# A change to a kernel

A Trainium2 kernel in raw Bass. Each change is traced through the code before it is run; then its result is given, and at the end why.

## The inputs

From the reference program:

~~~python
D_MODEL = 1024
BATCH = 1
SEQ = 512
DEPTH = 1
CTX_LEN = 256
GRID_W = 64
HEAD_DIM = 128
N_Q_HEADS = D_MODEL // HEAD_DIM
N_KV_HEADS = N_Q_HEADS // 4
GQA_GROUP = N_Q_HEADS // N_KV_HEADS
ROPE_AXIS_DIM = HEAD_DIM // 2
ROPE_THETA = 10000.0
Q_BLOCK = 128
CONV_DIM = D_MODEL
CONV_WIDTH = 31
PEER_HEADS = 8
PEER_N_KEYS = 128
PEER_EXPERTS = PEER_N_KEYS * PEER_N_KEYS
PEER_TOPK = 16
PEER_KEY_DIM = 256
PEER_HALF = PEER_KEY_DIM // 2
PEER_CHUNK = 128
N_MOD = 6
EPS = 1e-6
Q_W = N_Q_HEADS * HEAD_DIM
KV_W = N_KV_HEADS * HEAD_DIM
IN_SPLITS = (Q_W, Q_W + KV_W, Q_W + 2 * KV_W, Q_W + 2 * KV_W + 2 * CONV_DIM, Q_W + 2 * KV_W + 2 * CONV_DIM + D_MODEL)
IN_W = IN_SPLITS[-1] + D_MODEL
N_MIXERS = 4
HEAD_DIM_2 = 64
N_Q_HEADS_2 = D_MODEL // HEAD_DIM_2
N_KV_HEADS_2 = 4
GQA_GROUP_2 = N_Q_HEADS_2 // N_KV_HEADS_2
ATTN_Q_DIM = N_Q_HEADS_2 * HEAD_DIM_2
ATTN_KV_DIM = N_KV_HEADS_2 * HEAD_DIM_2
ATTN_IN_DIM = ATTN_Q_DIM + 2 * ATTN_KV_DIM
SWA_WINDOW = 128
def setup_inputs(seed=0):
    out = dict(first_inputs(seed))
    for name, value in second_inputs(seed + 1).items():
        if name != "x":
            out[name + "_2"] = value
    return out
def setup_inputs(seed=0):
    import zlib
    import numpy as np
    out = dict(_drawn_inputs(seed))
    spreads = {}
    factors = {'ctx': 4.949,
     'b_mod': 3.969,
     'norm1_g': 2.966,
     'q_norm_g': 8.0,
     'k_norm_g': 8.0,
     'conv_b': 8.0,
     'conv_ln_g': 3.062,
     'conv_ln_b': 8.0,
     'norm_mix_2': 5.83,
     'norm_ffn_2': 4.054,
     'swa_sinks_2': 30.808}
    for name, (base, spread) in spreads.items():
        noise = np.random.default_rng([zlib.crc32(name.encode()), seed]).standard_normal(out[name].shape)
        drawn = base * np.exp(spread * noise) if base else spread * noise
        out[name] = __import__('jax').numpy.asarray(drawn.astype(out[name].dtype))
    for name, factor in factors.items():
        out[name] = (out[name] * factor).astype(out[name].dtype)
    return out
~~~

## The kernel

This version passes the check below. Parts that the changes do not touch are left out, as marked.

~~~python
from contextlib import ExitStack
import concourse.bass as bass
from concourse import mybir
F32 = mybir.dt.float32
F32R = mybir.dt.float32r
BF16 = mybir.dt.bfloat16
U32 = mybir.dt.uint32
ACT = mybir.ActivationFunctionType
ALU = mybir.AluOpType
AX = mybir.AxisListType
P = 128
D = 1024
KT = D // P
T = 512
TT = T // P
# ... lines 16 to 24 left out
TOPK = 16
NK = 128
# ... lines 27 to 31 left out
RAW_SLOTS = 4
MOD1 = 2 * KT
MOD2A = 3 * KT
MOD_RING = RAW_SLOTS
U = MOD1
KV = U + 2 * KT
# ... lines 38 to 43 left out
EU = WQ + HP
EV = EU + NK
SW = EV + NK
# ... lines 47 to 51 left out
RAW = RAW_SLOTS
# ... lines 53 to 57 left out
DT = TT - 1
ND = DT * P
# ... lines 60 to 63 left out
SMALL = {}
# ... lines 65 to 83 left out
assert A_ROWS + 4 * RAW_SLOTS * P - 2 * P <= ARENA
# ... lines 85 to 95 left out
A_XEND = A_X + 4608
assert A_XEND <= ARENA
A_S = 0
A_V1 = 8192
A_I1 = A_V1 + 64 * TOPK
A_BS = A_I1 + 64 * TOPK
A_IJ = A_BS + 32 * TOPK
A_TK = A_IJ + 64 * TOPK
A_KEYS = A_TK + 2304
A_QK = 16384
A_OFF = A_QK + 2 * T
# ... lines 107 to 114 stand in the diff
A_K2 = A_Q2 + 8 * T
A_V2 = A_K2 + 2 * T
A_DIST = A_V2 + TT * 2 * P
A_S2 = A_DIST + 2 * 256
A_PT2 = A_S2 + 3 * 1024
A_FF = 0
A_R1 = A_FF + FT * T
assert A_R1 >= A_PT2 + 2 * 512
def build(nc, panels, mod2_d, small, xT_d, ctxT_d, rope_d, keys_d, dist_d, w_d, ge_d, out):
    with ExitStack() as ctx:
        def sb(name, shape, dt=F32):
            return ctx.enter_context(nc.sbuf_tensor(name, shape, dt))
        def sem(name):
            return ctx.enter_context(nc.semaphore(name))
        x = sb("x", [P, KT, T])
        raw = sb("raw", [P, RAW, D])
# ... lines 131 to 142 left out
        token = sb("token", [P, TT + 1])
# ... lines 144 to 147 left out
        ar = sb("ar", [P, ARENA])
        ps = ctx.enter_context(nc.psum_tensor("ps", [P, 8, T], F32))
        def area(at, *dims):
            n = 1
            for d in dims:
                n *= d
            v = ar[:, at:at + n]
            if len(dims) == 2:
                v = v.rearrange("p (a b) -> p a b", a=dims[0])
            elif len(dims) == 3:
                v = v.rearrange("p (a b c) -> p a b c", a=dims[0], b=dims[1])
            return v
        def col(name, i=0, n=1):
            at = SMALL[name][0] + i
            return sm[:, at:at + n]
        ident, ones, perm = col("ident", 0, P), col("ones", 0, P), col("perm", 0, P)
        f32 = lambda ap: ap.bitcast(F32)
        def sems(names):
            return [sem(n) for n in names.split()]
        landed = [sem(f"landed{i}") for i in range(RAW)]
        hi_ready = sem("hi_ready")
        lo_ready = sem("lo_ready")
        used = sem("used")
        bank_done = sem("bank_done")
        bank_free = sem("bank_free")
        small_in, x_in, ctx_in, rope_in, keys_in, dist_in, out_written = sems(
            "small_in x_in ctx_in rope_in keys_in dist_in out_written")
        mod_in = [sem(f"mod_in{i}") for i in range(3)]
        mod2_in = [sem(f"mod2_in{i}") for i in range(4)]
# ... lines 177 to 179 left out
        x_ready = sem("x_ready")
        gate_ready, pair_done, co_mul = sems("gate_ready pair_done co_mul")
        pad_ready = sem("pad_ready")
        tap_done = [sem(f"tap{t}_done") for t in range(KT)]
        ksq, kstat, krt, krstd, kn, krot, kcos, ksin, k_done = sems("ksq kstat krt krstd kn krot kcos ksin k_done")
        qn_ready, qsq, qstat, qrt, qrec, qscale = sems("qn_ready qsq qstat qrt qrec qscale")
        v_feat_ready, v_turned, v_done = sems("v_feat_ready v_turned v_done")
        sc_ready, top_ready, mx_ready, p_ready, rs_ready, pn_ready, pt_ready, pt_done, pv_ready, ohi_ready, o_ready = sems(
            "sc_ready top_ready mx_ready p_ready rs_ready pn_ready pt_ready pt_done pv_ready ohi_ready o_ready")
        cv_sum, cv_mu, cv_xc, cv_sq, cv_used, cv_rt, cv_rstd, cv_t, cv_act, cv_hi, cv_ready = sems(
            "cv_sum cv_mu cv_xc cv_sq cv_used cv_rt cv_rstd cv_t cv_act cv_hi cv_ready")
        mhi_ready, m_ready = sems("mhi_ready m_ready")
        qk_ready, s_ready, s_done, soft_d, soft_e, picks, pick_ready = sems(
            "qk_ready s_ready s_done soft_d soft_e picks pick_ready")
        zeros_ready, zero_out = sems("zeros_ready zero_out")
        scattered = [sem(f"scattered{t}") for t in range(DT)]
        vrow_in = [sem(f"vrow_in{i}") for i in range(VS)]
# ... lines 197 to 203 stand in the diff
            "sc2 bias2 mx2 nmx2 e2 snk2 den2 rec2 pn2 pt2 ptc2 pv2 ohi2 o2")
        gs_ready, up_ready, act_done, dhi_ready, dlo_ready, y2_done, out_done = sems("gs_ready up_ready act_done dhi_ready dlo_ready y2_done out_done")
        g_pad = area(A_G, KT, GW)
        conv = area(A_CONV, KT, T)
        kT = area(A_K, NKV, S1)
        v_tok = area(A_V, ST, 2 * P)
        qT = area(A_Q, NH, T)
        v_feat = area(A_VF, NKV, S1)
        q_scale = tiny[:, 16:16 + NH * TT]
        x_ctx = area(A_XCTX, KT, CTX)
        rstd_c = area(A_XCTX + KT * CTX, CTX)
        mod_rows = area(A_ROWS, (4 * RAW - 2) * P)
        sq_ctx = area(A_MOD + RAW * D, KT, CTX)
        mod_panels = area(A_MOD, MOD1 - MOD_RING, D)
        fold1 = g_pad[:, 3, PAD:PAD + T].rearrange("p (s c n) -> p s c n", s=2, c=2)
        mod_groups = ((0, raw[:, :, :], 4), (KT, mod_panels[:, 4:8, :], 4), (6, mod_panels[:, 2:4, :], 2),
                      (KT + 4, mod_panels[:, 8:12, :], 4))
        row_used = (4, 8, 10, 14)
        mod2_ring = area(A_MOD2, RAW, D)
# ... lines 223 to 228 left out
        probT = area(A_PT, 2, ST, P)
        merged = area(A_M, KT, T)
        scores = area(A_S, 64, NK)
        v1, i1 = area(A_V1, 64, TOPK), area(A_I1, 64, TOPK)
        best = area(A_BS, 32, TOPK)
        ij = area(A_IJ, 2, 32 * TOPK)
        keys = area(A_KEYS, HP, P)
        q_key = area(A_QK, 2, T)
        offs, vals = area(A_OFF, T).bitcast(U32), area(A_VAL, T)
        ge_slot = area(A_GE, 4, T)
        v_rows = area(A_VROW, VS, D)
# ... lines 240 to 246 stand in the diff
        v2_feat_sb = area(A_S2, 2, T)
        dist = area(A_DIST, 2, 256)
        s2 = area(A_S2, 3, 1024)
        p2T = area(A_PT2, 2, 512)
        hid = area(A_FF, FT, T)
        rstd1 = area(A_R1, T)
        gain3, root3 = gs1, gs1c
        def mod2_bank(n):
            return 7 if n < KT or n >= MOD2A else 6
        def z_slot(n):
            return KT - 1 if n == NK - 1 else n % 4
        def r_of(g):
            return g - U if g < EV else g - U - NK
        ROUNDS = 1 + (MOD_RING - MOD1) // RAW
        block = ctx.enter_context(nc.Block())
        @block.sync
        def _(sp):
            sp.dma_start(sm[:, :], small).then_inc(small_in, 16)
            def load(g, u):
                sp.dma_start(raw[:, u, :], panels[g]).then_inc(landed[u], 16)
            def load_dyn(i, g0, u):
                sp.wait_ge(lo_ready, i * 4 + (g0 + u - RAW + 1 - U))
                send(i, g0, u)
            def send(i, g0, u):
                sp.dma_start(raw[:, (g0 + u) % RAW, :],
                             panels[bass.ds(i * 4 + (g0 + u), 1)].rearrange("a p n -> (a p) n")).then_inc(landed[(g0 + u) % RAW], 16)
            for u in range(RAW):
                load(u, u)
            def load_mod(h):
                at = slice(MOD_RING + h * RAW, MOD_RING + (h + 1) * RAW)
                sp.dma_start(mod_panels[:, h * RAW:(h + 1) * RAW, :], panels[at].rearrange("a p n -> p a n")).then_inc(mod_in[h], 16)
            load_mod(1)
            sp.dma_start(x[:, :, :], xT_d).then_inc(x_in, 16)
            load_mod(0)
            load_mod(2)
            sp.dma_start(x_ctx, ctxT_d).then_inc(ctx_in, 16)
            for u in range(RAW):
                sp.wait_ge(used, u + 1)
                load(U + u, u)
            with sp.Fori(0, (KV - U - RAW) // 4) as i:
                for u in range(4):
                    load_dyn(i, U + RAW, u)
            for u in range(RAW):
                load_dyn(0, KV, u)
            sp.wait_ge(h_ready, 2 * KT)
            sp.dma_start(area(A_COS, 2, T), rope_d).then_inc(rope_in, 16)
            with sp.Fori(1, (AO + RAW - KV) // 4) as i:
                for u in range(4):
                    load_dyn(i, KV, u)
# ... lines 296 to 302 stand in the diff
                    load_dyn(i, KV, u)
            def load_mod2(n, slot):
                sp.dma_start(mod2_ring[:, slot, :], mod2_d[bass.ds(n, 1)].rearrange("a p n -> (a p) n")).then_inc(mod2_in[slot], 16)
            sp.wait_ge(o_ready, NH + 2)
            for n in range(RAW):
                load_mod2(n, n)
            def next_mod2(pair):
                sp.wait_ge(folds2, (pair - 1) * KT)
                for n in range(2 * pair, 2 * pair + 2):
                    load_mod2(n, n % RAW)
            pair_at = {3: 2, 4: 3, 8: 4, 9: 5, 11: 6, 12: 7, 13: 8, 14: 9, 19: 10, 20: 11, 21: 12, 22: 13, 23: 14, 24: 15}
            for n in range(2 * KT + 4):
                load_dyn(0, GC + RAW + n, 0)
                if n in pair_at:
                    next_mod2(pair_at[n])
            for u in range(4):
                load_dyn(0, WQ, u)
                if 2 * KT + 4 + u in pair_at:
                    next_mod2(pair_at[2 * KT + 4 + u])
            next_mod2(pair_at[2 * KT + 8])
            sp.wait_ge(h_ready, 3 * KT)
            sp.dma_start(keys, keys_d).then_inc(keys_in, 16)
# ... lines 325 to 347 stand in the diff
                for u in range(4):
                    load_dyn(i, SW, u)
            for u in range((PANELS - SW) % 4):
                load_dyn(0, PANELS - 2, u)
            for k in range(KT):
                sp.wait_ge(out_done, k + 1)
                sp.dma_start(out[:, k, :], x[:, k, :]).then_inc(out_written, 16)
            sp.wait_ge(out_written, 16 * KT)
        @block.tensor
        def _(pe):
            def panel(g, u, bank, hi, lo, free, ready=None, each=None):
                pe.wait_ge(lo_ready, g + (1 - U))
# ... lines 360 to 372 left out
            def two_panels(g, hi, lo, free, ready):
                def tile(u, k):
                    if k == 0:
                        pe.wait_ge(lo_ready, g + u + (1 - U))
# ... lines 377 to 391 left out
            def strips(first, count, hi, lo, after=None, ready=None, banks=(0, 1, 2, 3), two=False):
# ... lines 393 to 403 left out
                if count > 4:
                    with pe.Fori(1, count // 4) as i:
# ... lines 406 to 424 left out
            def turn_rows(g, bank):
                first, src, count = mod_groups[g]
                pe.wait_ge(row_ready, g + 1)
                for j in range(count):
                    at = 2 * (first + j)
                    last = pe.matmul(ps[:, bank, at:at + 2], mod_rows[0:2, g * RAW * P - (g == 3) * 2 * P + j * P:][:, 0:P], ident[0:2, 0:2],
# ... lines 431 to 433 left out
            for n in range(RAW):
                pe.wait_ge(landed[n], 16)
# ... lines 436 to 457 left out
            for n in range(2 * KT):
                if n == 0:
                    two_panels(U, a_hi, a_lo, r_of(U) + 1, (h_ready, 0))
                elif n > 1:
                    panel(U + n, n, ps[:, n % 4, :], a_hi, a_lo, r_of(U) + n + 1)
# ... lines 463 to 471 left out
            def head_stats(n, slot, width=T):
# ... lines 473 to 475 left out
                pe.matmul(ps[:, 4, 0:width], ones, sq[:, slot, 0:width], start=True, stop=True).then_inc(kstat, 1)
            def head_rot(m, slot, normed):
# ... lines 478 to 480 left out
                pe.matmul(ps[:, 5, :], perm, q_n[:, slot, :], start=True, stop=True).then_inc(krot, 1)
            def kv_panel(u):
                g = KV + u
                pe.wait_ge(lo_ready, g + (1 - U))
# ... lines 485 to 573 left out
            with pe.Fori(0, 2 * KT // 4) as i:
# ... lines 575 to 580 left out
            for done in tap_done:
                pe.wait_ge(done, TAPS)
# ... lines 583 to 608 left out
            def key_scores(i, u):
                if isinstance(i, int) and u == 3:
                    mod2_sums(7)
                for v in ((u - 1,) if 0 < u < 4 else (3,) if u == 4 else ()):
# ... lines 613 to 619 left out
                    for t in range(TT):
                        last = pe.matmul(ps[:, 4 + v, t * P:(t + 1) * P], q_key[:, v % 2, t * P:(t + 1) * P],
                                         keys[:, bass.ds(i * 4 + v, 1), :], start=True, stop=True)
                    last.then_inc(s_ready, 1)
            strips(WQ, HP, b_hi, b_lo, key_scores, (h_ready, 2 * KT), two=True)
            strips(EU, NK, b_hi, b_lo)
            pe.wait_ge(bank_free, r_of(EU) + NK + 4)
            def rows(g, u, n, split, hi, lo, first=False, last=False, cols=T, rest=None, slot=None):
                pe.wait_ge(lo_ready, g + (1 - U))
                pe.wait_ge(split, n + 1)
                at = u if slot is None else slot
                for d in range(KT):
                    w_h = whi[:, u % SPLIT, d * P:(d + 1) * P]
                    w_l = wlo[:, u % SPLIT, d * P:(d + 1) * P]
                    pe.matmul(ps[:, d, 0:cols], w_h, hi[:, at, 0:cols], start=first, stop=False)
                    pe.matmul(ps[:, d, 0:cols], w_h, lo[:, at, 0:cols], start=False, stop=False)
                    end = pe.matmul(ps[:, d, 0:cols], w_l, hi[:, at, 0:cols], start=False, stop=last)
# ... lines 637 to 642 left out
            def sparse_rows(d):
                if d == 0:
                    pe.wait_ge(v_added, PICKS)
                return pe.transpose(ps[:, d, ND:T], y_rows[:, d * P:(d + 1) * P], ident)
            for u in range(4):
                rows(EV + u, u, u, zlo_ready, a_hi, a_lo, u == 0, cols=ND)
            with pe.Fori(1, NK // 4 - 1) as i:
                for u in range(4):
                    rows(i * 4 + (EV + u), u, i * 4 + u, zlo_ready, a_hi, a_lo, cols=ND)
            for u in range(4):
                n = NK - 4 + u
                last = n == NK - 1
                rows(EV + n, u, n, zlo_ready, a_hi, a_lo, last=last, cols=ND, rest=sparse_rows if last else None, slot=z_slot(n))
# ... lines 656 to 674 left out
            def swa_scores(n):
                b, kt, half = groups[n]
                rows_ = slice(half * HD2, (half + 1) * HD2)
                if n >= 2:
                    pe.wait_ge(bias2, 4 * (n - 1))
                for r in range(4):
                    dst = ps[:, 2 * (n % 2) + r // 2, (r % 2) * 256 + (P if b == 0 else 0):(r % 2) * 256 + 256]
                    last = pe.matmul(dst, q2[rows_, kt * 4 + r, b * P:(b + 1) * P],
                                     k2[rows_, kt, max(b - 1, 0) * P:(b + 1) * P], start=True, stop=True)
# ... lines 684 to 694 left out
            def swa_values(n):
# ... lines 696 to 702 left out
                rows_ = slice(half * HD2, (half + 1) * HD2)
                kv = 2 * kt + half
                for s in tiles:
                    last = pe.matmul(ps[rows_, 6 + n % 2, :], v2[:, b - 1 + s, kv * HD2:(kv + 1) * HD2], p2T[:, s, :],
# ... lines 707 to 724 left out
            with pe.Fori(1, FT // 4) as i:
# ... lines 726 to 733 left out
        def _(act):
            def hi(g, u, i=None):
                act.wait_ge(landed[u % RAW], (g // 4 + ROUNDS) * 16 if i is None else i)
                act.wait_ge(used, g - SPLIT + 1)
                act.activation(whi[:, u % SPLIT, :], raw[:, u % RAW, :], ACT.Copy).then_inc(hi_ready, 1)
# ... lines 739 to 770 left out
            def row_copy(g):
                count = mod_groups[g][2]
                at = g * RAW * P - (g == 3) * 2 * P
                act.wait_ge(used, row_used[g])
                act.activation(mod_rows[0:2, at:at + count * P], ps[0:2, 5 + g % 2, 0:count * P], ACT.Copy).then_inc(row_ready, 1)
# ... lines 776 to 782 left out
            for u in range(2):
                act.wait_ge(landed[u], (U // 4 + ROUNDS) * 16)
                act.activation(whi[:, u, :], raw[:, u, :], ACT.Copy).then_inc(hi_ready, 1)
# ... lines 786 to 792 left out
            act.wait_ge(used, U + 1)
            hi_next(0, U, 1)
            act.wait_ge(used, U + 2)
# ... lines 796 to 798 left out
            def gates(first, count, bank_of):
                with act.Fori(0, count // 4) as i:
# ... lines 801 to 804 left out
            for n in range(2, 2 * KT):
                step(n // 4, U, n % 4)
# ... lines 807 to 812 left out
            def head_sq(n, slot, src, width=T):
                act.activation(sq[:, slot, 0:width], src, ACT.Square).then_inc(ksq, 1)
# ... lines 815 to 942 left out
            def only_panels(first, count):
                with act.Fori(0, count // 4) as i:
# ... lines 945 to 956 left out
            hi(WQ + 1, 1, ((WQ + 1) // 4 + ROUNDS) * 16)
            norm_hi(2, b_hi, lambda k: mod[:, 3 * KT + k, 0:1])
            def key_queries(n):
                u = n % 4
                if n:
                    hi_next(n // 4, WQ, u)
                act.wait_ge(used, WQ + n + 1)
                act.activation(q_key[:, u % 2, :], ps[:, u, :], ACT.Copy).then_inc(bank_free, 1)
                act.wait_ge(bank_free, 4 + r_of(WQ) + n + 1)
                act.sem_inc(qk_ready, 1)
            def gelu(i, u):
# ... lines 968 to 977 stand in the diff
                act.activation(rows_, rows_, ACT.Exp).then_inc(soft_e, 1)
            exp_after = [at - 2 for at in TOPS_AT]
            for n in range(exp_after[-1] + 1):
                if n < HP:
                    key_queries(n)
                else:
                    gelu((n - HP) // 4, (n - HP) % 4)
                if n in exp_after:
                    soft_exp(exp_after.index(n))
            first = exp_after[-1] + 1 - HP
            for n in range(first, -(-first // 4) * 4):
                gelu(n // 4, n % 4)
            with act.Fori(-(-first // 4), NK // 4) as i:
                for u in range(4):
                    gelu(i, u)
            def z_hi(i, u):
                n = i * 4 + u
                act.wait_ge(z_ready, n + 1)
                if not isinstance(n, int) or n >= 4:
                    act.wait_ge(used, n + (EV - 4 + 1))
                act.activation(a_hi[:, z_slot(n) if isinstance(n, int) else u % 4, 0:ND], z[:, u % 2, 0:ND], ACT.Copy).then_inc(zhi_ready, 1)
# ... lines 999 to 1001 left out
            for u in range(4):
                z_hi(0, u + 1)
                hi_next(0, EV, u)
            with act.Fori(1, NK // 4 - 1) as i:
                for u in range(4):
                    z_hi(i, u + 1)
                    hi_next(i, EV, u)
            for u in range(4):
                if u < 3:
                    z_hi(NK // 4 - 1, u + 1)
                hi_next(NK // 4 - 1, EV, u)
# ... lines 1013 to 1048 left out
            def swa_hi(n):
                b, kt, half = groups[n]
                act.wait_ge(pv2, n + 1)
                rows_ = slice(half * HD2, (half + 1) * HD2)
                act.activation(b_hi[rows_, kt * 4:kt * 4 + 4, b * P:(b + 1) * P],
                               ps[rows_, 6 + n % 2, :].rearrange("p (r t) -> p r t", r=4), ACT.Copy).then_inc(ohi2, 1)
# ... lines 1055 to 1082 left out
            with act.Fori(1, 2 * FT // 4) as i:
                gate_up(i)
            def hid_hi(i, u):
# ... lines 1086 to 1088 left out
                act.activation(b_hi[:, u % 4, :], hid[:, bass.ds(n, 1), :] if not isinstance(n, int) else hid[:, n, :],
# ... lines 1090 to 1095 left out
            with act.Fori(1, FT // 4) as i:
# ... lines 1097 to 1103 left out
        def _(dve):
            def lo(g, u):
                dve.wait_ge(hi_ready, g + (1 - U))
                dve.tensor_tensor(wlo[:, u % SPLIT, :], raw[:, u % RAW, :], f32(whi[:, u % SPLIT, :]), ALU.subtract).then_inc(lo_ready, 1)
            def lo_next(i, first, u):
                lo(i * 4 + (first + u + 1), u + 1)
            def done(i, first, u):
# ... lines 1111 to 1118 left out
            def norm_apply(m, src, gain, shift, hi_, lo_, width=T, r=rstd[:, :], middle=None):
                def low(k):
                    dve.wait_ge(nhi_ready, m * KT + k + 1)
                    dve.scalar_tensor_tensor(lo_[:, k, 0:width], nt[:, k % 2, 0:width], shift(k), f32(hi_[:, k, 0:width]),
                                             ALU.add, ALU.subtract).then_inc(h_ready, 1)
# ... lines 1124 to 1135 left out
            def add_sq(n, k, acc):
# ... lines 1137 to 1139 left out
                dve.tensor_tensor(acc, acc, sq[:, k % 2, :], ALU.add).then_inc(sq_used, 2 if k == 1 else 1)
            def fold(chains_, sem_, base, ks=range(KT)):
                count = len(chains_)
                for k in ks:
                    for c, (dst, src, cond) in enumerate(chains_):
# ... lines 1145 to 1147 left out
                        else:
                            dve.wait_ge(sem_, base + ((k - 1) * count + c + 1))
                            dve.scalar_tensor_tensor(dst, w, by, dst, ALU.mult, ALU.add).then_inc(sem_, 1)
# ... lines 1151 to 1156 left out
            def add_bias(half, bank, sem_):
                at = slice(half * KT // 2, (half + 1) * KT // 2)
                halves = lambda ap: ap.rearrange("p (a n) c -> p a n c", a=2)[:, :, at, :]
                dve.tensor_tensor(halves(mod[:, 0:MOD1, :]), halves(ps[:, bank, 0:2 * MOD1].rearrange("p (n c) -> p n c", c=2)),
                                  halves(col("b_mod", 0, MOD1).unsqueeze(2).to_broadcast([P, MOD1, 2])), ALU.add).then_inc(sem_, 1)
                dve.wait_ge(sem_, 1)
                for c, dst in enumerate((gs1, gs1c)):
                    dve.scalar_tensor_tensor(dst[:, at], mod[:, KT + half * KT // 2:KT + (half + 1) * KT // 2, c], 1.0, col("norm1", half * KT // 2, KT // 2),
                                             ALU.add, ALU.mult).then_inc(sem_, 1)
                dve.wait_ge(sem_, 3)
            lo(U, 0)
# ... lines 1168 to 1171 left out
            def other_half():
                lo(U + 1, 1)
                dve.wait_ge(used, U)
# ... lines 1175 to 1178 left out
            def tap(tile, j):
# ... lines 1180 to 1183 left out
                if j == 0:
                    dve.tensor_scalar(acc, src, w, col("conv_b", tile), ALU.mult, ALU.add).then_inc(tap_done[tile], 1)
                else:
                    dve.wait_ge(tap_done[tile], j)
                    dve.scalar_tensor_tensor(acc, src, w, acc, ALU.mult, ALU.add).then_inc(tap_done[tile], 1)
            dve.wait_ge(pad_ready, 1)
            def ctx_low(k):
                dve.wait_ge(nhi_ready, KT + k + 1)
                dve.scalar_tensor_tensor(b_lo[:, k, 0:CTX], nt[:, k % 2, 0:CTX], mod[:, k, 1:2], f32(b_hi[:, k, 0:CTX]),
                                         ALU.add, ALU.subtract).then_inc(h_ready, 1)
# ... lines 1194 to 1207 left out
            for p in range(KT):
                lo(U + 2 * p + 2, 2 * p + 2)
# ... lines 1210 to 1214 left out
                lo(U + 2 * p + 3, 2 * p + 3)
                dve.wait_ge(used, U + 2 * p + 2)
# ... lines 1217 to 1233 left out
            def head_turn(m, slot, dst):
                dve.tensor_tensor(q_rot[:, 0, :], q_n[:, slot, :], cos, ALU.mult).then_inc(kcos, 1)
# ... lines 1236 to 1239 left out
                dve.tensor_tensor(dst, q_rot[:, 0, :], q_rot[:, 1, :], ALU.add).then_inc(k_done, 1)
# ... lines 1241 to 1350 left out
            def fold_half(q, half):
# ... lines 1352 to 1354 left out
                for n in range(2 * pair, 2 * pair + 2):
                    dve.wait_ge(mod2_in[n % RAW], (q + 1) * 16)
                at, ring = q % 2 * 4 + 2 * half, 2 * half
                fold([(fold2[:, at:at + 2, :], mod2_ring[:, ring:ring + 2, :], 0)], folds2, pair * KT)
# ... lines 1359 to 1390 left out
            for k in range(KT):
# ... lines 1392 to 1397 left out
                dve.tensor_tensor(merged[:, k, :], merged[:, k, :], nt[:, k % 2, :], ALU.add).then_inc(pair_done, 1)
# ... lines 1399 to 1404 left out
            def add_mod2(first, count):
                dve.wait_ge(summed2, first + count)
                dve.tensor_tensor(mod[:, MOD1 + first:MOD1 + first + count, 0], ps[:, mod2_bank(first), first:first + count],
                                  col("b_mod", MOD1 + first, count), ALU.add).then_inc(mod_done, 1)
            add_mod2(0, KT)
            dve.wait_ge(mod_done, 4)
            def add_to_x(first, count, gain, ready0, arrived):
                with dve.Fori(0, count // 4) as i:
                    for u in range(4):
                        arrived(i, first, u)
                        n = i * 4 + u
                        xn = x[:, bass.ds(n, 1), :]
                        if gain is None:
                            dve.tensor_tensor(xn, ps[:, u, :], xn, ALU.add).then_inc(x_ready, 1)
                        else:
                            dve.scalar_tensor_tensor(xn, ps[:, u, :], mod[:, bass.ds(n + gain, 1), 0], xn, ALU.mult, ALU.add).then_inc(x_ready, 1)
                        dve.wait_ge(x_ready, n + (ready0 + 1))
                        dve.sem_inc(bank_free, 1)
            for k in range(KT):
# ... lines 1424 to 1427 left out
                done(0, WO, k)
                dve.scalar_tensor_tensor(x[:, k, :], ps[:, k % 4, :], mod[:, 2 * KT + k, 0:1], x[:, k, :], ALU.mult, ALU.add).then_inc(x_ready, 1)
# ... lines 1430 to 1433 left out
                if k == 6:
                    add_mod2(KT, 2 * KT)
                    dve.wait_ge(mod_done, 5)
                    dve.scalar_tensor_tensor(gs2[:, :], mod[:, 4 * KT:5 * KT, 0], 1.0, col("norm2", 0, KT), ALU.add, ALU.mult).then_inc(mod_done, 1)
# ... lines 1438 to 1443 left out
            i1u = i1.bitcast(U32)
            HK = TT * TOPK
# ... lines 1446 to 1454 left out
            def pick(ins):
                ins.then_inc(picks, 1)
                pick_n[0] += 1
                return pick_n[0]
            def picked(n=None):
                dve.wait_ge(picks, pick_n[0] if n is None else n)
            def top16(src, rep, vals_, idx, before=None):
                made = [pick(dve.max(v[:, 0:8], s)) for v, s in zip(vals_, src)]
                for c, (m, v, s, r, x) in enumerate(zip(list(made), vals_, src, rep, idx)):
                    if c == C // 2:
                        next_lo()
                    picked(m)
                    dve.memset(held[:, c:c + 1], 0.0)
                    pick(dve.max_index(x[:, 0:8], v[:, 0:8], s))
                    made.append(pick(dve.match_replace(r, v[:, 0:8], s, -3.0e38)))
                again = []
                for m, v, r in zip(made[len(src):], vals_, rep):
                    picked(m)
                    again.append(pick(dve.max(v[:, 8:16], r)))
                next_lo()
                for c, (m, v, r, x) in enumerate(zip(again, vals_, rep, idx)):
                    picked(m)
                    dve.memset(held[:, C + c:C + c + 1], 0.0)
                    pick(dve.max_index(x[:, 8:16], v[:, 8:16], r))
            C = TT
            s_rep = [area(A_TK + c * NK, NK) for c in range(C)]
# ... lines 1481 to 1483 left out
            pos = area(A_TK + 2 * C * 256, C, TOPK).bitcast(U32)
            pos2 = area(A_TK + 2 * C * 256 + C * TOPK, 2, C * TOPK).bitcast(U32)
# ... lines 1486 to 1488 left out
            assert A_TK + 2 * C * 256 + 3 * C * TOPK <= A_KEYS
            def axis_tops(h, c):
                rows_ = range((2 * h + c) * TT, (2 * h + c + 1) * TT)
                dve.wait_ge(s_done, 2 * h + c + 1)
                picked()
                top16([scores[:, n, :] for n in rows_], s_rep, [v1[:, n, :] for n in rows_], [i1u[:, n, :] for n in rows_])
            def pair_tops(h):
                rows_ = range(h * TT, (h + 1) * TT)
                first = 2 * h * TT
                picked()
                for t in range(TT):
                    pick(dve.tensor_tensor(cand[t], v1[:, first + t, :].unsqueeze(2).to_broadcast([P, TOPK, TOPK]),
                                           v1[:, first + TT + t, :].unsqueeze(1).to_broadcast([P, TOPK, TOPK]), ALU.add))
                picked()
                next_lo()
                top16([flat(v) for v in cand], cand_rep, [best[:, n, :] for n in rows_], [pos[:, t, :] for t in range(TT)])
                picked()
                next_lo()
                pick(dve.tensor_scalar(pos2[:, 0, :], flat(pos), 4, None, ALU.logical_shift_right))
                pick(dve.tensor_scalar(pos2[:, 1, :], flat(pos), TOPK - 1, None, ALU.bitwise_and))
                picked()
                pick(dve.tensor_tensor(eq.rearrange("p c k a -> p (c k) a"), flat(pos2).unsqueeze(2).to_broadcast([P, 2 * C * TOPK, TOPK]),
                                       iota16.unsqueeze(1).to_broadcast([P, 2 * C * TOPK, TOPK]), ALU.is_equal))
                picked()
                for c in range(2):
                    by = i1u[:, first + c * TT:first + (c + 1) * TT, :]
                    e = eq[:, c, :, :].rearrange("p (t k) a -> p t k a", k=TOPK)
                    pick(dve.tensor_tensor(e, e, by.unsqueeze(2).to_broadcast([P, C, TOPK, TOPK]), ALU.mult))
                    if c == 0:
                        next_lo()
                picked()
                pick(dve.tensor_reduce(ij[:, :, h * HK:(h + 1) * HK], eq, AX.X, ALU.add))
                next_lo()
                w = best[:, h * TT:(h + 1) * TT, :]
                pick(dve.tensor_copy(mx.unsqueeze(2), w[:, :, 0:1]))
                picked()
                dve.tensor_tensor(w, w, mx.unsqueeze(2).to_broadcast([P, TT, TOPK]), ALU.subtract).then_inc(soft_d, 1)
            eid = ij[:, 0, :]
# ... lines 1527 to 1537 stand in the diff
                pick(dve.reciprocal(den, den))
# ... lines 1539 to 1546 stand in the diff
                    return
                same = area(A_TK, TOPK, h, TOPK)
                spent = 0
                def between():
                    nonlocal spent
                    spent += h
                    if spent > 11:
                        next_lo()
                        spent = 0
                earlier = lambda ap, t: ap.rearrange("p (h t k) -> p h t k", t=TT, k=TOPK)[:, 0:h, t, :]
                for t in range(DT):
                    a_ = slice(h * HK + t * TOPK, h * HK + (t + 1) * TOPK)
                    pick(dve.tensor_tensor(same, eid[:, a_].unsqueeze(2).unsqueeze(3).to_broadcast([P, TOPK, h, TOPK]),
                                           earlier(eid, t).unsqueeze(1).to_broadcast([P, TOPK, h, TOPK]), ALU.is_equal))
                    between()
                    picked()
                    pick(dve.tensor_tensor(same, same, earlier(flat(best), t).unsqueeze(1).to_broadcast([P, TOPK, h, TOPK]), ALU.mult))
                    between()
                    picked()
                    pick(dve.tensor_reduce(more, same.rearrange("p a h k -> p a (h k)"), AX.X, ALU.add))
                    picked()
                    dve.tensor_tensor(vals[:, a_], w[:, t, :], more, ALU.add).then_inc(pick_ready, 1)
                    dve.wait_ge(pick_ready, h * DT + t + 1)
                    between()
            fold_half(7, 0)
            next_lo()
            fold_half(7, 1)
            next_lo()
            next_lo()
            add_mod2(MOD2A, KT)
            dve.wait_ge(mod_done, 7)
            pick(dve.tensor_tensor(s_rep[0], ident, col("iota", 0, P), ALU.mult))
            picked()
# ... lines 1580 to 1586 stand in the diff
                if h:
                    token_picks(h - 1)
                axis_tops(h, 1)
                next_lo()
                pair_tops(h)
                assert lo_n[0] == TOPS_AT[h], (h, lo_n[0])
            token_picks(PH - 1)
            picks_made.append(pick_n[0])
            while lo_n[0] <= HP + NK:
                next_lo()
            picked()
# ... lines 1598 to 1608 stand in the diff
            def add_row(s):
                h = s // TOPK
                if s % TOPK == 0:
                    c_ = slice(h * TOPK, (h + 1) * TOPK)
                    dve.wait_ge(gpick_in[h % 2], 16 * TOPK * (h // 2 + 1))
                    dve.tensor_tensor(w_pick[:, c_], w_pick[:, c_], g_pick[:, c_], ALU.mult).then_inc(cw_ready, 1)
                    dve.wait_ge(cw_ready, h + 1)
                dve.wait_ge(vrow_in[s % VS], 16 * (s // VS + 1))
                by = w_pick[:, s:s + 1]
                if s == 0:
                    dve.tensor_scalar(y_rows, v_rows[:, 0, :], by, None, ALU.mult).then_inc(v_added, 1)
                else:
                    dve.wait_ge(v_added, s)
                    dve.scalar_tensor_tensor(y_rows, v_rows[:, s % VS, :], by, y_rows, ALU.mult, ALU.add).then_inc(v_added, 1)
# ... lines 1623 to 1626 left out
            for n in range(NK):
                if n + 2 < NK:
                    weigh(n + 2)
                lo(EV + n + 1, (n + 1) % 4)
                if n + 1 < NK:
                    z_lo(n + 1)
                while added < min(PICKS, max(0, n - 7) * PICKS // (NK - 12)):
                    add_row(added)
                    added += 1
            assert added == PICKS
# ... lines 1637 to 1644 left out
            for k in range(KT):
                await_bank(k, 0, SW)
                dve.scalar_tensor_tensor(x[:, k, :], ps[:, k, :], mod[:, 5 * KT + k, 0:1], x[:, k, :], ALU.mult, ALU.add).then_inc(y_done, 1)
# ... lines 1648 to 1680 left out
            def swa_bias(n):
# ... lines 1682 to 1690 left out
                for r in range(4):
                    h = 8 * kt + 4 * half + r
                    at = P if b == 0 else 0
                    dve.scalar_tensor_tensor(s2[:, n % 3, r * 256 + at:(r + 1) * 256], dist[:, 0, at:256], col("slopes", h),
                                             ps[:, 2 * (n % 2) + r // 2, (r % 2) * 256 + at:(r % 2) * 256 + 256],
                                             ALU.mult, ALU.add).then_inc(bias2, 1)
# ... lines 1697 to 1704 left out
            def swa_norm(n):
# ... lines 1706 to 1708 left out
                dve.tensor_tensor(tiny[:, o + 8:o + 12], tiny[:, o + 8:o + 12], tiny[:, o + 12:o + 16], ALU.add).then_inc(den2, 1)
# ... lines 1710 to 1714 left out
            def swa_lo(n):
                b, kt, half = groups[n]
                rows_ = slice(half * HD2, (half + 1) * HD2)
                dve.wait_ge(ohi2, n + 1)
                at = slice(b * P, (b + 1) * P)
                dve.tensor_tensor(b_lo[rows_, kt * 4:kt * 4 + 4, at], ps[rows_, 6 + n % 2, :].rearrange("p (r t) -> p r t", r=4),
                                  f32(b_hi[rows_, kt * 4:kt * 4 + 4, at]), ALU.subtract).then_inc(o2, 1)
# ... lines 1722 to 1734 left out
            for k in range(KT):
                step(k // 4, SO, k % 4)
                dve.tensor_tensor(x[:, k, :], ps[:, k % 4, :], x[:, k, :], ALU.add).then_inc(x_ready, 1)
# ... lines 1738 to 1744 left out
            def gate_up(i, first=False):
                for u in range(4):
# ... lines 1747 to 1757 left out
                    else:
                        at = slice(p, p + 1) if isinstance(p, int) else bass.ds(p, 1)
                        dve.tensor_tensor(hid[:, at, :], ps[:, u, :], rstd[:, :], ALU.mult).then_inc(up_ready, 1)
# ... lines 1761 to 1763 left out
                        dve.tensor_tensor(hid[:, at, :], hid[:, at, :], sq[:, u // 2, :], ALU.mult).then_inc(act_done, 1)
            gate_up(0, True)
            with dve.Fori(1, 2 * FT // 4) as i:
                gate_up(i)
            def hid_lo(i, u):
                n = i * 4 + u
                dve.wait_ge(dhi_ready, n + 1)
                dve.tensor_tensor(b_lo[:, u % 4, :], hid[:, bass.ds(n, 1), :] if not isinstance(n, int) else hid[:, n, :],
                                  f32(b_hi[:, u % 4, :]), ALU.subtract).then_inc(dlo_ready, 1)
            hid_lo(0, 0)
            with dve.Fori(0, FT // 4) as i:
# ... lines 1775 to 1779 left out
            for k in range(KT):
                await_bank(k, 1, PANELS)
                dve.tensor_tensor(x[:, k, :], ps[:, k, :], x[:, k, :], ALU.add).then_inc(y2_done, 1)
# ... lines 1783 to 1787 left out
        def _(pool):
# ... lines 1789 to 1791 left out
            experts = w_d.rearrange("i j (t o) -> (i j t) o", o=1)
            def column(s):
                h, k = s // TOPK, s % TOPK
                at = (h * TT + DT) * TOPK + k
                return slice(at, at + 1)
            gelus_ = ge_d.rearrange("i j (t o) -> (i j t) o", o=1)
            v_table = panels.rearrange("g p n -> (g p) n")
            def gather_row(s):
                if s >= VS:
                    pool.wait_ge(v_added, s - VS + 1)
                nc.gpsimd.indirect_dma_start(v_rows[:, s % VS, :], None, v_table,
                                             bass.IndirectOffsetOnAxis(vals[:, column(s)].bitcast(U32), 0)).then_inc(vrow_in[s % VS], 16)
            def gather_gelu(s):
# ... lines 1805 to 1807 left out
                nc.gpsimd.indirect_dma_start(g_pick[:, s:s + 1], None, gelus_,
                                             bass.IndirectOffsetOnAxis(offs[:, column(s)], 0)).then_inc(gpick_in[h % 2], 16)
            pool.wait_ge(zero_out, 16 * ZEROS)
            for h in range(PH):
                if h == PH - 1:
                    pool.wait_ge(picks, picks_made[0])
                    for s in range(VS):
                        gather_row(s)
                for t in range(DT):
                    pool.wait_ge(pick_ready, h * DT + t + 1)
                    if h:
                        pool.wait_ge(scattered[t], 16 * TOPK * h)
                    for k in range((h * TT + t) * TOPK, (h * TT + t + 1) * TOPK):
                        c = (h * DT + t) * TOPK + k % TOPK
                        if c % PACE == 0:
                            pool.wait_ge(lo_ready, WQ - U + PACE_AT + c // PACE)
# ... lines 1824 to 1830 stand in the diff
                if s + TOPK < PICKS:
                    gather_gelu(s + TOPK)
                if s + VS < PICKS:
                    gather_row(s + VS)
def kernel(**inputs):
    import numpy as np
    import concourse.bacc as _bacc
    from concourse.bass_utils import run_bass_kernel_spmd as _run
    a = {k: np.asarray(v) for k, v in inputs.items()}
    f = np.float32
    def columns(w):
        n = w.shape[1] // P
# ... lines 1843 to 1860 left out
    panels = np.concatenate([
        w_mod[:MOD1], pairs(conv_a, conv_b), w_k, w_v, w_q, pairs(gate_a, columns(a["w_attn_o"][0])),
        gate_c, columns(a["w_conv_o"][0]), columns(a["w_out"][0]), columns(a["peer_wq"][0]),
        a["peer_u"][0].reshape(NK, P, KT, P).transpose(0, 3, 2, 1).reshape(NK, P, D), a["peer_v"][0].reshape(NK, P, D),
        s_kv, s_q, s_out, pairs(gu[0:FT], gu[FT:]), a["ffn_w_down_2"][0].reshape(FT, P, D)])
    assert panels.shape == (PANELS, P, D)
# ... lines 1867 to 1873 left out
        first = d % half < quarter
# ... lines 1875 to 1890 left out
    assert small.shape == (P, SMALL_N)
    arrays = {
        "panels": panels, "mod2": w_mod[MOD1:], "small": small,
        "xT": a["x"][0].T.reshape(KT, P, T).transpose(1, 0, 2), "ctxT": a["ctx"][0].T.reshape(KT, P, CTX).transpose(1, 0, 2),
        "rope": rope, "keys": a["peer_keys"][0].reshape(HP, NK, P).transpose(2, 0, 1), "dist": dist}
# ... lines 1896 to 1898 left out
    w_d = nc.dram_tensor("w_scratch", (NK, P, T), F32, kind="Internal").ap()
    ge_d = nc.dram_tensor("gelu_scratch", (NK, P, T), F32, kind="Internal").ap()
    out = nc.dram_tensor("out", (P, KT, T), F32, kind="ExternalOutput").ap()
    build(nc, *aps, w_d, ge_d, out)
    r = _run(nc, [arrays], core_ids=[0])
    return np.ascontiguousarray(r.results[0]["out"].transpose(2, 1, 0).reshape(1, T, D))
~~~

## The check

Each version is built for the chip and then run in the instruction-level simulator with its race detector on. The run must end, and the outputs must be finite and agree with the reference within bounds. A version can fail by a data race, a semaphore race, a deadlock, NaN or inf, wrong values, a read of memory that it has not written, or a refusal by the build. The simulator fills memory that was never written with NaN and refuses most reads of bytes that still belong to an earlier tile.

## Change 1, to the kernel above

~~~diff
--- before.py
+++ after.py
@@ -107,8 +107,9 @@
 A_VAL = A_OFF + T
 A_GE = A_VAL + T
 assert A_FOLD + 8 * P <= A_KEYS and A_KEYS + HP * P <= 16384 and A_GE + 4 * T <= ARENA
-A_WR, A_GR, A_Z = 0, 4 * T, 8 * T
+A_WR, A_GR, A_Z = 0, 8 * ND, 18 * ND
 A_VROW = A_V1
+assert A_Z + 2 * ND <= A_VROW
 A_CW = A_GE + 4 * T
 assert A_VROW + VS * D <= A_QK and A_CW + 2 * PICKS <= ARENA
 A_Q2 = 0
@@ -197,7 +198,7 @@
         gpick_in = [sem(f"gpick_in{i}") for i in range(2)]
         cw_ready, v_added = sems("cw_ready v_added")
         ge_out = [sem(f"ge_out{i}") for i in range(4)]
-        wg_in = [sem(f"wg_in{i}") for i in range(4)]
+        wg_in = [sem(f"wg_in{i}") for i in range(2)]
         z_ready, zhi_ready, zlo_ready, y_done, y1_ready, fold_g, fold_s = sems("z_ready zhi_ready zlo_ready y_done y1_ready fold_g fold_s")
         v2_feat, v2_turned, v2_done = sems("v2_feat v2_turned v2_done")
         sc2, bias2, mx2, nmx2, e2, snk2, den2, rec2, pn2, pt2, ptc2, pv2, ohi2, o2 = sems(
@@ -240,7 +241,12 @@
         w_pick, g_pick = area(A_CW, PICKS), area(A_CW + PICKS, PICKS)
         y_rows = nt[:, :, :].rearrange("p a t -> p (a t)")
         picks_made = []
-        w_ring, ge_ring, z = area(A_WR, 4, T), area(A_GR, 4, T), area(A_Z, 2, T)
+        w_ring, ge_ring, z = area(A_WR, 2, 4, ND), area(A_GR, 2, 4, ND), area(A_Z, 2, ND)
+        w_flat, ge_flat = w_d.rearrange("i j t -> (i j t)"), ge_d.rearrange("i j t -> (i j t)")
+        TAIL = NK * P * ND
+        w_rows = w_flat[0:TAIL].rearrange("(j i t) -> j i t", i=NK, t=ND)
+        ge_rows = ge_flat[0:TAIL].rearrange("(j i t) -> j i t", i=NK, t=ND)
+        ge_tail = ge_flat[TAIL:NK * P * T].rearrange("(j i t) -> j i t", i=NK, t=P)
         q2 = area(A_Q2, 8, T)
         k2 = area(A_K2, 2, T)
         v2 = area(A_V2, TT, 2 * P)
@@ -296,7 +302,7 @@
             sp.wait_ge(zeros_ready, 1)
             for n in range(ZEROS):
                 rows_ = slice(n * NK // ZEROS, (n + 1) * NK // ZEROS)
-                sp.dma_start(w_d[rows_, :, 0:ND].rearrange("i j t -> j i t"),
+                sp.dma_start(w_rows[:, rows_, :],
                              rstd[:, 0:ND].unsqueeze(1).to_broadcast([P, NK // ZEROS, ND])).then_inc(zero_out, 16)
             with sp.Fori((AO + RAW - KV) // 4, (GC + RAW - KV) // 4) as i:
                 for u in range(4):
@@ -325,23 +331,32 @@
             with sp.Fori(1, (EV - WQ) // 4) as i:
                 for u in range(4):
                     load_dyn(i, WQ, u)
-            def load_wg(i, u):
-                sp.dma_start(w_ring[:, u, 0:ND], w_d[bass.ds(i * 4 + u, 1), :, 0:ND].rearrange("a p n -> (a p) n")).then_inc(wg_in[u], 16)
-                sp.dma_start(ge_ring[:, u, 0:ND], ge_d[bass.ds(i * 4 + u, 1), :, 0:ND].rearrange("a p n -> (a p) n")).then_inc(wg_in[u], 16)
+            def load_wg(first, slot):
+                sp.dma_start(w_ring[:, slot, :, :], w_rows[:, first, :]).then_inc(wg_in[slot], 16)
+                sp.dma_start(ge_ring[:, slot, :, :], ge_rows[:, first, :]).then_inc(wg_in[slot], 16)
             for done in scattered:
                 sp.wait_ge(done, 16 * PH * TOPK)
-            for u in range(4):
-                sp.wait_ge(ge_out[u], 16)
-                load_wg(0, u)
+            for done in ge_out:
+                sp.wait_ge(done, 32)
+            load_wg(slice(0, 4), 0)
             for u in range(4):
                 load_dyn(0, EV, u)
             for done in ge_out:
-                sp.wait_ge(done, 16 * (NK // 4))
-            with sp.Fori(1, NK // 4) as i:
-                for u in range(4):
-                    load_dyn(i, EV, u)
-                    sp.wait_ge(z_ready, i * 4 + (u - 4 + 1))
-                    load_wg(i, u)
+                sp.wait_ge(done, 32 * (NK // 4))
+            load_wg(slice(4, 8), 1)
+            def load_ev(i, c, u):
+                sp.wait_ge(lo_ready, i * 8 + (EV + c + u - RAW + 1 - U))
+                sp.dma_start(raw[:, (EV + c + u) % RAW, :],
+                             panels[bass.ds(i * 8 + (EV + c + u), 1)].rearrange("a p n -> (a p) n")).then_inc(landed[(EV + c + u) % RAW], 16)
+            with sp.Fori(0, NK // 8 - 1) as i:
+                for c in (4, 8):
+                    for u in range(4):
+                        load_ev(i, c, u)
+                        if u == 1:
+                            sp.wait_ge(z_ready, i * 8 + c)
+                            load_wg(bass.ds(i * 8 + (c + 4), 4), c // 4 % 2 ^ 1)
+            for u in range(4):
+                load_ev(NK // 8 - 1, 4, u)
             sp.wait_ge(z_ready, NK)
             sp.dma_start(area(A_DIST, 2, 256), dist_d).then_inc(dist_in, 16)
             with sp.Fori(0, (PANELS - SW) // 4) as i:
@@ -968,10 +983,12 @@
                 hi_next(i, EU, u)
                 act.wait_ge(used, i * 4 + (EU + u + 1))
                 if not isinstance(i, int) or i:
-                    act.wait_ge(ge_out[u], i * 16)
+                    act.wait_ge(ge_out[u], i * 32)
                 act.activation(ge_slot[:, u, :], ps[:, u, :], ACT.Gelu).then_inc(bank_free, 1)
                 act.wait_ge(bank_free, i * 4 + (4 + r_of(EU) + u + 1))
-                act.dma_start(ge_d[bass.ds(i * 4 + u, 1)].rearrange("a p n -> (a p) n"), ge_slot[:, u, :]).then_inc(ge_out[u], 16)
+                at = bass.ds(i * 4 + u, 1)
+                act.dma_start(ge_rows[:, at, :].rearrange("p a n -> p (a n)"), ge_slot[:, u, 0:ND]).then_inc(ge_out[u], 16)
+                act.dma_start(ge_tail[:, at, :].rearrange("p a n -> p (a n)"), ge_slot[:, u, ND:T]).then_inc(ge_out[u], 16)
             def soft_exp(h):
                 act.wait_ge(soft_d, h + 1)
                 rows_ = best[:, h * TT:(h + 1) * TT, :]
@@ -1527,11 +1544,15 @@
             def token_picks(h):
                 at_ = slice(h * HK, (h + 1) * HK)
                 w = best[:, h * TT:(h + 1) * TT, :]
-                pick(dve.scalar_tensor_tensor(eid[:, at_], ij[:, 0, at_], float(NK), ij[:, 1, at_], ALU.mult, ALU.add))
+                a_ = slice(h * HK + DT * TOPK, (h + 1) * HK)
+                pick(dve.scalar_tensor_tensor(vals[:, a_], ij[:, 0, a_], float(NK), ij[:, 1, a_], ALU.mult, ALU.add))
+                picked()
+                pick(dve.tensor_scalar(vals[:, a_].bitcast(U32), vals[:, a_], float(EV * P), None, ALU.add))
+                pick(dve.scalar_tensor_tensor(eid[:, at_], ij[:, 1, at_], float(NK), ij[:, 0, at_], ALU.mult, ALU.add))
                 picked()
                 for t in range(TT):
                     a_ = slice(h * HK + t * TOPK, h * HK + (t + 1) * TOPK)
-                    pick(dve.tensor_scalar(offs[:, a_], eid[:, a_], float(T), token[:, t:t + 1], ALU.mult, ALU.add))
+                    pick(dve.tensor_scalar(offs[:, a_], eid[:, a_], float(ND if t < DT else P), token[:, t:t + 1], ALU.mult, ALU.add))
                 dve.wait_ge(soft_e, h + 1)
                 pick(dve.tensor_reduce(den, w, AX.X, ALU.add))
                 picked()
@@ -1539,8 +1560,6 @@
                 picked()
                 pick(dve.tensor_tensor(w, w, den.unsqueeze(2).to_broadcast([P, TT, TOPK]), ALU.mult))
                 picked()
-                a_ = slice(h * HK + DT * TOPK, (h + 1) * HK)
-                pick(dve.tensor_scalar(vals[:, a_].bitcast(U32), eid[:, a_], float(EV * P), None, ALU.add))
                 pick(dve.tensor_copy(w_pick[:, h * TOPK:(h + 1) * TOPK], w[:, DT, :]))
                 if h == 0:
                     dve.tensor_copy(vals[:, 0:DT * TOPK], flat(w[:, 0:DT, :])).then_inc(pick_ready, DT)
@@ -1580,7 +1599,7 @@
             pick(dve.tensor_reduce(token[:, 0:1], s_rep[0], AX.X, ALU.add))
             picked()
             for t in range(1, TT):
-                pick(dve.tensor_scalar(token[:, t:t + 1], token[:, 0:1], float(t * P), None, ALU.add))
+                pick(dve.tensor_scalar(token[:, t:t + 1], token[:, 0:1], float(t * P if t < DT else TAIL), None, ALU.add))
             for h in range(PH):
                 axis_tops(h, 0)
                 next_lo()
@@ -1598,11 +1617,11 @@
             dve.tensor_tensor(gain3[:, :], col("final1", 0, KT), col("mix", 0, KT), ALU.mult).then_inc(fold_g, 1)
             dve.tensor_tensor(root3[:, :], col("final1", 0, KT), col("final1", 0, KT), ALU.mult).then_inc(fold_g, 1)
             def weigh(n):
-                slot = n % 4
-                dve.wait_ge(wg_in[slot], (n // 4 + 1) * 32)
+                slot, at = n // 4 % 2, n % 4
+                dve.wait_ge(wg_in[slot], (n // 8 + 1) * 32)
                 if n >= 2:
                     dve.wait_ge(zlo_ready, n - 1)
-                dve.tensor_tensor(z[:, n % 2, 0:ND], w_ring[:, slot, 0:ND], ge_ring[:, slot, 0:ND], ALU.mult).then_inc(z_ready, 1)
+                dve.tensor_tensor(z[:, n % 2, 0:ND], w_ring[:, slot, at, :], ge_ring[:, slot, at, :], ALU.mult).then_inc(z_ready, 1)
             def z_lo(n):
                 dve.wait_ge(zhi_ready, n + 1)
                 dve.tensor_tensor(a_lo[:, z_slot(n), 0:ND], z[:, n % 2, 0:ND], f32(a_hi[:, z_slot(n), 0:ND]), ALU.subtract).then_inc(zlo_ready, 1)
@@ -1824,7 +1843,7 @@
                         nc.gpsimd.indirect_dma_start(experts, bass.IndirectOffsetOnAxis(offs[:, k:k + 1], 0), vals[:, k:k + 1], None)\
                           .then_inc(scattered[t], 16)
             for done in ge_out:
-                pool.wait_ge(done, 16 * (NK // 4))
+                pool.wait_ge(done, 32 * (NK // 4))
             for s in range(TOPK):
                 gather_gelu(s)
             for s in range(PICKS):
~~~

### Trace

1. The hunks in order.
 - Arena: `A_WR, A_GR, A_Z = 0, 8 * ND, 18 * ND`, plus an assert.
 - `wg_in` goes from four semaphores to two.
 - Rings become `[2, 4, ND]` and z becomes `[2, ND]`. The DRAM scratch is seen through `w_rows`, `ge_rows` and `ge_tail`, all ordered (j, i, t).
 - The zeroing DMAs write `w_rows`.
 - SP: `load_wg` moves four rows per DMA, and there is a new EV load loop of 8 panels per trip.
 - ACT: `gelu` issues two stores, so `ge_out` rises by 32.
 - DVE: `token_picks` computes vals early, swaps eid and changes the `offs` scale. `token[:, 3]` gets TAIL. `weigh` takes new slots and counts.
 - Pool: `ge_out` is waited at `32 * (NK // 4)`.

2. Arena. ND = 384. w_ring takes 2*4*384 = 3072 words, [0, 3072). ge_ring takes [3072, 6144). z starts at 6912 and takes 768, ending at 7680, below A_VROW = 8192. Do the rings hit live data? `scores` fills 64*128 = [0, 8192), and its last reader is the top-16 work of the last head. SP waits for all of `scattered` at `16 * PH * TOPK` first, and those scatters need that head's picks. The old contents are dead.

3. Next tenants. A_K2 = 4096, A_V2 = 5120, A_DIST = 6144, A_S2 = 6656. The dist DMA is issued after `z_ready, NK` and fills [6144, 6656), while z may still be read. That range lies in the gap between ge_ring's end at 6144 and z at 6912, so there is no overlap. v2_feat_sb at [6656, 7680) does cover z. Its data come from the SW panels, which PE runs after `rows(EV + 127)`. That call waits `zlo_ready` at 128, which follows both z_hi's and z_lo's reads. The writers of q2, k2 and v2 stand behind the same chain.

4. DRAM views. TAIL = 128*128*384 = 6291456. w_rows(j, i, t) sits at (j*128+i)*384+t. ge_tail holds 8388608-6291456 = 2097152 = 128^3 elements, so its inferred j is 128. Zeroing writes `w_rows[:, rows_, :]`, shape [128, 128/ZEROS, 384], the same as the broadcast source. All of [0, TAIL) is covered. Pool waits `zero_out` before scattering.

5. Is the orientation right? Panel EU+i is built as `(NK, P, KT, P).transpose(0, 3, 2, 1)`, so its output partition is j and n is i. The gelu store at `ge_rows[:, n, :]` therefore places (j, i, t). The new eid is `ij[:, 1]*NK + ij[:, 0]` = j*128+i. offs for t<3 is eid*384 + p + 128t, at most 16383*384+383 = 6291455, within TAIL. For t=3 it is eid*128 + p + TAIL, at most 2097024+127+6291456 = 8388607. That is the last element and is below 2^24, so fp32 is exact. Scatters only use t < DT; the tail offsets serve `gather_gelu`. The two agree.

6. v-row indices. `vals[:, a_]` gets ij0*128+ij1, then `picked()`, then EV*P is added in place into the U32 view. Each element lands on its own address, with identical input and output patterns. The Trainium skill's VectorE page warns about partial overlap in the two-port mode; this overlap is total. Does the eid write destroy ij0 too soon? eid is ij[:, 0], and the first instruction's read is closed by the `picked()` before it. The eid instruction itself is in place at equal addresses. A second `picked()` precedes the offs reads. h==0 copies only columns 0:48, while a_ is 48:64, so nothing overwrites the indices. `gather_row` waits `picks_made[0]`, taken from the counter after the last head, so the extra picks are counted. Duplicate detection compares eids all built the same way, and the swapped id is still one-to-one.

7. gelu semaphores. Trip i waits `ge_out[u] >= 32*i` when exactly 2*i DMAs were issued on it. This is the full total, so partial completions cannot meet it. The Trainium skill's DMA page warns of two in-flight DMAs sharing a semaphore; here only the full sum is ever used. SP's `wait_ge(done, 32)`: the second pair is issued only after 32 is reached, so 32 means both stores of the first pair landed. That holds for all four u, so rows 0..3 are present. The final value is 32*32 = 1024, waited by SP and by Pool. ge_slot is not overwritten until the same full count.

8. Chunk 0's load reads rows 0..3 of every j while ACT may still store rows 4 and up. By address these are disjoint, though interleaved: row 3 ends at j*49152+1536 and row 4 begins there. Likewise w chunk 0 is read after every scatter. Chunk 1's load comes after the 1024 wait.

9. SP loop. i runs 0..14, c is 4 or 8, and m = 8i+c. load_ev covers panels m..m+3: the first trip 4..11, i=7 gives 60..67, i=14 gives 116..123, and the tail call gives 124..127. None is missed. The wait is `lo_ready >= m+u-3+EV-U`, i.e. panel m+u-4 is finished. The raw slot is constant since 8i is a multiple of 4.
 For load_wg, c=4 gives first = 8i+8 and slot 1^1 = 0. c=8 gives first = 8i+12 and slot 0^1 = 1. Chunk 2i+2 goes to slot 0 and chunk 2i+3 to slot 1. The last is i=14: first 124, chunk 31, slot 1.

10. Ring reuse. At m=4, slot 0 held n=0..3 and the wait is z_ready 4. At m=8, slot 1 held 4..7 and the wait is 8. At m=120, slot 1 held 116..119 and the wait is 120. Each covers the completed reads. weigh(n) waits `wg_in[n//4%2] >= (n//8+1)*32`: n=4 slot 1 at 32, n=8 slot 0 at 64, n=127 slot 1 at 512. That many were issued, and the next pair for a slot needs z_ready from this one, so partial increments of a later pair cannot mix in.

11. Deadlock? SP at m has loaded panels to m+1 and waits z_ready m, reached by weigh(m-1) in DVE iteration m-3. Before that DVE needs lo(EV+m-3), long loaded, and chunk m/4-1, present. weigh(m) at iteration m-2 needs chunk m/4, loaded one step earlier (chunk 1 before the loop). lo(EV+m+2) at iteration m+1 needs load_ev u=2, released by lo of panel m-2. weigh(m+4) at m+2 needs the chunk just sent. add_row depends on Pool gathers, whose waits are ge_out and v_added; SP has itself waited for the full ge_out before this loop, and the v_added counts a gather needs come from earlier add_row calls in DVE's order, so neither closes a cycle at this SP position.

12. The first z steps and some waits of the SWA phase are left out. Other uses of `token[:, 3]`, if any, are not printed. Two-source and scalar VectorE forms on full-partition SBUF tiles are legal. The stores slice a dynamic index of count 1 in the middle dimension, which merges with the contiguous t.

13. Weighing: no fault found. The riskiest access is the four-row refill of a ring slot, closed by `sp.wait_ge(z_ready, i * 8 + c)`. Next is the dist DMA beside z, closed by the `18 * ND` placement. The remaining doubt is how interleaved DRAM ranges and unseen lines behave. The forecast is a pass.

Verdict before the run: it passes the check (chance of passing: 86 in 100).

### Result

The version passed the check. It also gave the right result on a Trainium2 chip.

## Why change 1 passed

A near version failed with a data race:

~~~text
RaceCondition: Single-core race (core 0)
WRITE(ar) without proper synchronization with prior op READ(ar) which is Activation instruction #1117, but this WRITE is only synchronized with Activation instructions through #1116. The current op is SDMA packets on HWDGE queue of SP (qSPDynamicHW) engines 0,1,2,3,4,5,6,7,8,9,10,11,12,13,14,15 (#480 on engine 0).
Prior Instruction I-7388 : ACT Activation wait:S[used]>=351 out=[dt.float32r@a_hi_set+1024:[[4096, 128], [1, 384]]] in=[dt.float32@ar_set+6144:[[20736, 128], [1, 384]], 0, 1, 0] func=ActivationFunctionType.Copy  update:S[zhi_ready]++1
[cut]
~~~

From that version to this one:

~~~diff
--- before.py
+++ after.py
@@ -108,5 +108,5 @@
 A_GE = A_VAL + T
 assert A_FOLD + 8 * P <= A_KEYS and A_KEYS + HP * P <= 16384 and A_GE + 4 * T <= ARENA
-A_WR, A_GR, A_Z = 0, 8 * ND, 16 * ND
+A_WR, A_GR, A_Z = 0, 8 * ND, 18 * ND
 A_VROW = A_V1
 assert A_Z + 2 * ND <= A_VROW
~~~

The tightest place is the early load `sp.dma_start(area(A_DIST, 2, 256), dist_d)`, issued after `sp.wait_ge(z_ready, NK)`. A_DIST is 6144, so it writes words 6144 to 6655. `z_ready` at 128 proves only that `weigh(127)` ran. That call waited for `zlo_ready` at 126, so ACT is proven through `z_hi(125)`. `z_hi(126)` may still be reading z slot 0.

The near version had `A_Z` at `16 * ND` = 6144, which put slot 0 on the dist tile. Its message shows an ACT Copy reading `ar_set+6144`, 384 wide, into `a_hi_set+1024`, which is slot 2, with `used` >= 351. The panel list gives EV = 228, so n = 351 - 225 = 126. The SP write was ordered only through Activation #1116, one short of #1117. The message does not name the DMA's tile, but from the EV phase on, the dist load is the only printed SP load into `ar` that reaches word 6144: the two rings end there and the panel loads go to `raw`.

`18 * ND` moves z to 6912 to 7679. The dist load then falls in the gap after `ge_ring`, which ends at 6144. The kernel before the change had z at 4096 to 5119, also clear of it. The rule that an access needs an ordering wait comes from the message; the addresses and counts come from the code.

The trace in hindsight. The forecast was right. Step 3 decided it: it saw the dist load issued "while z may still be read" and closed it by address, which is exactly what the near run confirms. Step 13 ranks this second, behind the ring refill; the refill is closed by the `z_ready` wait as step 10 counts it.

One list is short. Step 11 says of the Pool gathers "whose waits are ge_out and v_added"; the printed Pool code before and between them also waits on `zero_out`, `picks`, `pick_ready`, `scattered` and `lo_ready`. The pass shows no deadlock. Step 3's claim on v2_feat_sb, and step 12, rest partly on left-out lines; the pass settles them for the simulator. The correct result on the chip is reported separately.

To carry over. When a change moves or grows a buffer in a hand-laid arena, compare its new range with the next phase's early DMA targets, and count which reads the DMA's wait really proves: a count of double-buffer writes leaves the last reads unproven.
